# A change to a kernel

A Trainium2 kernel in raw Bass. Each change is traced through the code before it is run; then its result is given, and at the end why.

## The inputs

From the reference program:

~~~python
D_MODEL = 1024
BATCH = 1
SEQ = 256
DEPTH = 2
CTX_LEN = 256
GRID_W = 64
EPS = 1e-6
MLA_HEADS = 4
MLA_Q_RANK = 256
MLA_KV_RANK = 128
MLA_NOPE = 64
MLA_ROPE = 32
MLA_V = 64
ROPE_BASE = 10000.0
Q_BLOCK = 128
NA_HEADS = 4
NA_DIM = 64
NA_KR = 8
NA_KC = 16
ML_HEADS = 4
ML_QK = 64
ML_V = 128
ML_CHUNK = 128
N_EXPERTS = 16
D_EXPERT = 1024
EC_FACTOR = 2
MLA_W = MLA_HEADS * MLA_V
NA_W = NA_HEADS * NA_DIM
ML_W = ML_HEADS * ML_V
IN_SIZES = (MLA_Q_RANK, MLA_KV_RANK, MLA_ROPE,
            NA_W, NA_W, NA_W,
            ML_HEADS * ML_QK, ML_HEADS * ML_QK, ML_W, ML_W, 4 * ML_HEADS,
            3 * D_MODEL)
D_IN = sum(IN_SIZES)
kernel_name = 'hybrid_mla_natten_mlstm_ecmoe_diffusion'
_drawn_inputs = setup_inputs
def setup_inputs(seed: int = 0) -> dict:
    key = jax.random.key(seed)
    ks = iter(jax.random.split(key, 32))
    nrm = lambda shape, scale: jax.random.normal(next(ks), shape, jnp.float32) * scale
    L, D = DEPTH, D_MODEL
    f_bias = jnp.linspace(3.0, 6.0, ML_HEADS)
    gate_base = jnp.concatenate([jnp.zeros(ML_HEADS), f_bias, jnp.zeros(ML_HEADS), f_bias])
    return {
        'x': nrm((BATCH, SEQ, D), 1.0),
        'c': nrm((BATCH, D), 1.0),
        'ctx': nrm((BATCH, CTX_LEN, D), 1.0),
        'c_ctx': nrm((D,), 1.0),
        'w_mod': nrm((L, D, 6 * D), 0.5 * D ** -0.5),
        'b_mod': nrm((L, 6 * D), 0.02),
        'g_pre1': 1.0 + nrm((L, D), 0.02),
        'g_post1': 1.0 + nrm((L, D), 0.02),
        'g_pre2': 1.0 + nrm((L, D), 0.02),
        'g_post2': 1.0 + nrm((L, D), 0.02),
        'w_in': nrm((L, D, D_IN), D ** -0.5),
        'g_q': 1.0 + nrm((L, MLA_Q_RANK), 0.02),
        'g_kv': 1.0 + nrm((L, MLA_KV_RANK), 0.02),
        'w_uq': nrm((L, MLA_Q_RANK, MLA_HEADS, MLA_NOPE + MLA_ROPE), MLA_Q_RANK ** -0.5),
        'w_ukv': nrm((L, MLA_KV_RANK, MLA_HEADS, MLA_NOPE + MLA_V), MLA_KV_RANK ** -0.5),
        'rpb': nrm((L, NA_HEADS, 2 * NA_KR - 1, 2 * NA_KC - 1), 0.1),
        'b_ml_gates': gate_base + nrm((L, 4 * ML_HEADS), 0.1),
        'g_ml': 1.0 + nrm((L, ML_W), 0.02),
        'w_br_mla': nrm((L, MLA_W, D), MLA_W ** -0.5),
        'w_br_na': nrm((L, NA_W, D), NA_W ** -0.5),
        'w_br_ml': nrm((L, ML_W, D), ML_W ** -0.5),
        'w_out': nrm((L, D, D), D ** -0.5),
        'w_router': nrm((L, D, N_EXPERTS), D ** -0.5),
        'w_e1': nrm((L, N_EXPERTS, D, D_EXPERT), D ** -0.5),
        'w_e3': nrm((L, N_EXPERTS, D, D_EXPERT), D ** -0.5),
        'w_e2': nrm((L, N_EXPERTS, D_EXPERT, D), D_EXPERT ** -0.5),
    }
def setup_inputs(seed=0):
    import zlib
    import numpy as np
    out = dict(_drawn_inputs(seed))
    spreads = {}
    factors = {'g_post2': 3.091, 'g_q': 7.716, 'g_kv': 2.715, 'rpb': 5.281}
    for name, (base, spread) in spreads.items():
        noise = np.random.default_rng([zlib.crc32(name.encode()), seed]).standard_normal(out[name].shape)
        drawn = base * np.exp(spread * noise) if base else spread * noise
        out[name] = jnp.asarray(drawn.astype(out[name].dtype))
    for name, factor in factors.items():
        out[name] = (out[name] * factor).astype(out[name].dtype)
    return out
~~~

## The kernel

This version passes the check below. Parts that the changes do not touch are left out, as marked.

~~~python
from contextlib import ExitStack
import numpy as np
import concourse.bass as bass
from concourse import mybir
F32 = mybir.dt.float32
ALU = mybir.AluOpType
ACT = mybir.ActivationFunctionType
AX = mybir.AxisListType
P = 128
D = 1024
KD = D // P
CTX = 256
SEQ = 256
T = CTX + SEQ
# ... lines 15 to 25 left out
N_EXP = 16
CAP = 32
GROUP = P // CAP
SLOTS = 7
SLOT = 2048
# ... lines 31 to 37 stand in the diff
    nf = ROPE // 4
    inv = (np.float32(10000.0) ** (-np.arange(nf, dtype=np.float32) / np.float32(nf))).astype(np.float32)
# ... lines 40 to 46 left out
        self.streams = [0, 1] if n == 0 else [1]
# ... lines 48 to 52 left out
        self.units = [(kind, 2 * hp + i, t) for kind in ("mla", "na") for hp in range(HEADS // 2) for t in self.chunks
                      for i in range(2)]
# ... lines 55 to 59 left out
LAYER0 = dict(
# ... lines 61 to 66 left out
    attn_v=UNITS0 // 2, attn_o=UNITS0 // 2, weight_sums=52, products=91, part_copied=54, gate_added=48, token_sums=4, mg_sig=24, mg_branch=24, mg_used=24, merged=KD,
# ... lines 68 to 70 left out
    hid_ready=N_EXP, hid_tr=N_EXP, hidT_ready=N_EXP, y_taken=N_EXP + 1, y_parts=1,
    scattered=32, ya_added=25, post2_squared=5,
# ... lines 73 to 83 stand in the diff
    loads = [("modcols", q, k) for q in range(2) for k in range(KD)] if layer == 0 else []
    for c, ks in zip((C_MQ, C_MK, C_MV, C_MV + BLK, C_NQ, C_NK, C_NV), FIRST_SUMMED[layer]):
# ... lines 86 to 89 left out
        loads += [("mod", *MOD_GROUPS[FIRST_GROUP[layer]], k) for k in ks]
# ... lines 91 to 113 left out
def _assign_banks():
    turn = 0
# ... lines 116 to 127 left out
        same = [i for i, c in enumerate(PROJECTION_BANK) if c == b]
# ... lines 129 to 135 left out
GROUPS = N_EXP // GROUP
# ... lines 137 to 146 left out
    _n += len(ring_loads(_l)) + len(EXPERT_LOADS)
SPARE = [{3: "gains", 26: "ctx_rows", 14: "yg", 17: "xst1", 20: "ya0", 23: "ya1", 56: "mix0", 72: "mix1", 88: "mix2", 104: "mix3", 120: "held", 136: "mixer_consts",
# ... lines 149 to 158 stand in the diff
            slot = name
            if name is None:
                slot, turn = turn % SLOTS, turn + 1
            count[slot] = count.get(slot, 0) + 1
            PREVIOUS.append(last.get(slot))
            last[slot] = len(SLOT_OF)
            SLOT_OF.append(slot)
            USE.append(count[slot])
# ... lines 167 to 169 left out
EARLY, BLOCKS = 4, 13
# ... lines 171 to 191 left out
def ended(l, i):
    first = early_products(l, i) if i else 0
    return [divmod(p, 7) for p in range(7 * EARLY) if first <= 4 * p + 3 < early_products(l, i + 1)]
def branch_bank(u):
    return 3 + u % 2
def max_load(layer, u):
    return BASE[layer] + ring_loads(layer).index(("max", layer, u // 4))
def issue_order(l):
    order = [(w, None) for w in weight_loads(l)]
    experts = [(("expert", l, *a), j) for j, a in enumerate(EXPERT_LOADS)]
    def pick(js):
# ... lines 203 to 212 stand in the diff
def backbone(nc, x, c, ctx, c_ctx, w_mod, b_mod, g_pre1, g_post1, g_pre2, g_post2, w_in, g_q, g_kv, w_uq, w_ukv,
             rpb, b_ml_gates, g_ml, w_br_mla, w_br_na, w_br_ml, w_out, w_router, w_e1, w_e3, w_e2, rope, out):
    with ExitStack() as stack:
# ... lines 216 to 218 left out
        def sem(name):
            if name not in sems:
                sems[name] = stack.enter_context(nc.semaphore(name))
            return sems[name]
        layers = [Layer(0), Layer(1)]
        X = sb("X", 4, D)
        ring = sb("ring", SLOTS, SLOT)
# ... lines 226 to 229 left out
        def gate_row(l, g):
            return row[0 if g == 2 else 2 - l]
# ... lines 232 to 247 left out
        cT = sb("cT", KD, 32)
# ... lines 249 to 251 left out
        pick = sb("pick", 2, 32)
# ... lines 253 to 257 left out
        def view(at, *dims):
            n = int(np.prod(dims))
            assert at + n <= ARENA, (at, dims)
            v = arena[:, at:at + n]
            if len(dims) == 1:
                return v
            names = "abcde"[:len(dims)]
            return v.rearrange(f"p ({' '.join(names)}) -> p {' '.join(names)}",
                               **{k: d for k, d in zip(names, dims)})
# ... lines 267 to 271 left out
        first_acc = [[view(4096, SLOT), view(6144, SLOT)], [None, ctx_acc]]
# ... lines 273 to 305 left out
        branches = [view(12304 + 4096 * b, SLOT).rearrange("p (k n) -> p k n", k=KD) for b in range(2)]
        merged = view(8192, KD, T)
        mod_acc = [view(20992, SLOT), view(18448, SLOT)]
        Ym = view(14336, 4, D)
# ... lines 310 to 316 stand in the diff
        Yg = view(12288, 2, D)
# ... lines 318 to 322 left out
        router_place = view(22016, SLOT)
# ... lines 324 to 352 left out
        ps = stack.enter_context(nc.psum_tensor("ps", [P, 8, 512], F32))
        COL_C, COL_GQ, COL_GKV, COL_GML = 0, 16, 20, 22
        def mod_col(l, vec, k, s):
            return modT[:, l, vec // 2, k % 4, 2 * (vec % 2) + k // 4, s:s + 1]
        SH1, SC1, GT1, SH2, SC2, GT2 = range(6)
        spare_slots = {"held": held[:, :], **{f"mix{i}": view(SLOT * i, SLOT) for i in range(4)},
# ... lines 359 to 369 left out
        def landed(n):
            return sem(f"weights_landed_{SLOT_OF[n]}")
        maxima = nc.dram_tensor("maxima", [2, 2 * HEADS, T], F32)
        gates1 = nc.dram_tensor("gates1", [2, 2, D], F32)
# ... lines 374 to 377 left out
        def _(sp):
# ... lines 379 to 383 left out
            def spare_free(l, name):
                if (l, name) in ((0, "ctx_rows"), (1, "xst1")):
# ... lines 386 to 393 stand in the diff
                    else:
                        sp.wait_ge(sem("mg_branch"), 24)
                elif name == "ctx_rows":
                    sp.wait_ge(sem("h1_tr"), 2 * 2)
                    sp.wait_ge(sem("mod_summed"), 5)
                elif name == "mixer_consts" and l == 0:
                    sp.wait_ge(sem("mg_branch"), 24)
                elif name == "mixer_consts":
                    sp.wait_ge(sem("roped"), before("roped", l) + 1)
# ... lines 403 to 410 stand in the diff
                    if l:
# ... lines 412 to 414 left out
                elif name in ("ya1", "gains"):
# ... lines 416 to 426 stand in the diff
                elif PREVIOUS[n] is not None:
                    sp.wait_ge(used, PREVIOUS[n] + 1)
                sp.dma_start(dst, src).then_inc(landed(n), 16)
# ... lines 430 to 442 stand in the diff
                        sp.wait_ge(sem("mg_branch"), before("mg_branch", l) + (16 if l else 24))
                        sp.wait_ge(sem("mod_summed"), 5 if l else 3)
                        for s in layers[l].streams:
                            sp.dma_start(G1[:, s, :], gates1[l, s:s + 1, :].to_broadcast([P, D])).then_inc(sem(f"gate1_landed_{s}"), 16)
                        continue
                    n = n_ring if j is None else n_expert + j
                    if kind == "branch":
                        jp = a[0]
# ... lines 451 to 460 stand in the diff
                        for k0, w in ((0, w_br_mla), (2, w_br_na), (4, w_br_ml)):
                            k1 = k0 + w.shape[1] // P
                            sp.dma_start(branches[jp % 2][:, k0:k1, :], w[lw, :, cols].rearrange("(k p) n -> p k n", p=P))\
                              .then_inc(sem(f"branch_landed_{jp % 2}"), 16)
                        continue
                    if kind == "max":
                        L, half = layers[l], a[0]
# ... lines 468 to 497 left out
            for n_out, (s, cols) in enumerate(((0, slice(0, D)), (1, slice(0, 512)), (1, slice(512, D)))):
                sp.wait_ge(sem("x_post2"), before("x_post2", 1) + n_out + 1)
                sp.dma_start(out[0, s * P:(s + 1) * P, cols], X[:, 2 + s, cols]).then_inc(sem("out_stored"), 16)
            sp.wait_ge(sem("out_stored"), 48)
        @block.gpsimd
        def _(pool):
# ... lines 504 to 506 left out
                ins.then_inc(sem("pool_own"), 1)
                pool.wait_ge(sem("pool_own"), done[0])
# ... lines 509 to 527 left out
            def params_again():
# ... lines 529 to 531 left out
                router_load(1)
                params(1)
# ... lines 534 to 540 stand in the diff
                pool.nop().then_inc(sem("masks_again"), 1)
                params_mla_kv(1)
                pool.dma_start(rope_t[64:96, :, :], rope).then_inc(sem("rope_loaded"), 16)
            rows_loaded = [0]
            def mod_rows_load(o):
                l, g = MOD_GROUPS[o]
                if o:
                    pool.wait_ge(sem("mod_row"), o)
# ... lines 549 to 575 left out
            def mod_rows(o):
                mod_rows_load(o)
                mod_rows_wait()
# ... lines 579 to 673 left out
            def token_sums(l):
# ... lines 675 to 681 left out
                pool.tensor_tensor(S1, A21, A22, ALU.add).then_inc(sem("token_sums"), 1)
# ... lines 683 to 696 left out
            def weight_sums(l, n, which=range(4)):
# ... lines 698 to 703 left out
                for i in which:
                    o, a, b, last_read = ((t1, t2, t3, t4) if n < EARLY else (t1, t2, t4, t3))[i]
                    if n and last_read:
                        pool.wait_ge(sem("products"), product_done(l, n - 1, last_read))
                    if i:
                        pool.wait_ge(sem("weight_sums"), made + i)
                    subtract(o, a, b).then_inc(sem("weight_sums"), 1)
            def gate_sums_made(l):
# ... lines 712 to 723 stand in the diff
                pool.wait_ge(sem("mod_col"), 6 if l else 3)
                pool.wait_ge(sem("proj_ready"), pj_index(l, "q3") + 1)
                for s in layers[l].streams:
                    for kh in range(2):
                        ks = slice(4 * kh, 4 * kh + 4)
# ... lines 729 to 759 left out
        def _(pe):
# ... lines 761 to 774 left out
            def keep_clock(n, b):
                for _ in range(n):
                    pe.matmul(ps[:, b, 0:P], ident[:, :], ident[:, :], start=True, stop=True)
# ... lines 778 to 783 left out
            def mods_done(l, u):
                mods = mods_summed(l, u - 2) + mods_summed(l, u - 1)
                if mods:
                    o, k = mods[-1]
                    pe.wait_ge(sem("mod_part"), KD * (o - 1) + k + 1)
                taken[0] += len(mods)
                return len(mods)
            def mod_sum(o, acc):
                pe.wait_ge(sem("mod_part"), KD * o)
                pe.wait_ge(sem("mod_row"), o)
                streams = mod_streams(o)
                for s in streams:
                    for j in range(4):
                        mm = pe.matmul(ps[32 * j:32 * j + 32, 6, :], pick[:, s, :], acc[s][:, 512 * j:512 * j + 512],
                                       start=s == streams[0], stop=s == 1, skip_group_check=True)
                mm.then_inc(sem("mod_summed"), 1)
# ... lines 800 to 809 stand in the diff
                if q:
# ... lines 811 to 816 left out
            def mod_turn(o):
                l, g = MOD_GROUPS[o]
                src = mod_tmp[:, :] if g == 0 else gate_row(l, g)
                pe.wait_ge(sem("mod_row"), o + 1)
                if o:
                    pe.wait_ge(sem("mod_col"), o)
                for b in range(4):
                    cols = slice(128 * b, 128 * b + 128) if g == 0 else paired(b)
                    mm = transpose(ps[:, 7, 128 * b:128 * b + 128], src[:, cols], P)
                mm.then_inc(sem("mod_tr"), 1)
# ... lines 827 to 836 left out
            def first_mods(step):
                ks = FIRST_SUMMED[l][step]
                if ks:
                    pe.wait_ge(sem("mod_part"), KD * (FIRST_GROUP[l] - 1) + ks[-1] + 1)
# ... lines 841 to 863 left out
            for l, L in enumerate(layers):
# ... lines 865 to 1040 left out
                            pe.wait_ge(sem("mod_part"), KD * FIRST_GROUP[l])
# ... lines 1042 to 1097 left out
                def score(i):
                    kind, h, t = L.units[i]
# ... lines 1100 to 1108 left out
                def turn(i):
                    kind, h, t = L.units[i]
# ... lines 1111 to 1117 left out
                def values(i):
                    kind, h, t = L.units[i]
# ... lines 1120 to 1129 left out
                def gate_matmul(n, p, k, w):
# ... lines 1131 to 1134 left out
                    A, B, C = (ps[:, b, 0:L_TOKENS[l] // 2] for b in product_banks(n))
# ... lines 1136 to 1139 left out
                    if k == 0:
# ... lines 1141 to 1150 left out
                        elif name == "P6":
                            pe.wait_ge(sem("token_sums"), tokens + 2)
                            pe.wait_ge(sem("weight_sums"), sums + 2)
                            pe.wait_ge(sem("part_copied"), copied + 1)
                        elif name == "P5":
                            pe.wait_ge(sem("weight_sums"), sums + 1)
# ... lines 1157 to 1160 left out
                        elif name == "P7":
                            pe.wait_ge(sem("token_sums"), tokens + 3)
                            pe.wait_ge(sem("weight_sums"), sums + (3 if early_ else 4))
# ... lines 1164 to 1167 left out
                        else:
                            pe.wait_ge(sem("weight_sums"), sums + (4 if early_ else 3))
                            pe.wait_ge(sem("gate_added"), added + (2 if early_ else 1))
                    first = ("P1", "P2", "P5") if early_ else ("P1", "P2", "P5", "P4")
# ... lines 1172 to 1187 left out
                for i in range(nu + 2):
                    if i == 0:
                        pe.wait_ge(sem("mod_row"), FIRST_GROUP[l] + 1)
# ... lines 1191 to 1212 left out
                def branch_product(u, wb):
                    jp, m, half = u // 6, u // 2 % 3, u % 2
                    cols = slice(half * P, (half + 1) * P)
# ... lines 1216 to 1229 left out
                    mm.then_inc(sem("mg_branch"), 1)
# ... lines 1231 to 1260 left out
                for t in L.chunks:
                    for nb in range(D // BLK):
                        if t == L.chunks[-1] and nb == 2:
                            pe.wait_ge(sem("router_scaled"), l + 1)
                            pe.wait_ge(sem("mod_col"), 6 if l else 4)
# ... lines 1266 to 1320 left out
                for j in range(L.nt):
                    turn_rows(j)
                    if l and j == 0:
                        pe.wait_ge(sem("shift_taken"), l + 1)
                        keep_clock(5, 7)
                pe.wait_ge(sem("wo_taken"), before("wo_taken", l) + o)
                firsts, last = list(range(L.nt - 1)), [L.nt - 1]
                logit_parts(firsts)
# ... lines 1329 to 1342 stand in the diff
                    mm = transpose(ps[0:R, 2, c2 * P:(c2 + 1) * P],
# ... lines 1344 to 1353 left out
                def gather(g, pieces):
                    pe.wait_ge(sem("rows_scaled"), before("rows_scaled", l) + 2 * L.ns * (g + 1))
                    if g >= 2:
# ... lines 1357 to 1364 stand in the diff
                                mm = pe.matmul(ps[:, 4 + 2 * s + b, i * P:(i + 1) * P], X[:, 2 * s + c2, paired(k)],
                                               Srs[l][:, si, c2, :], start=c2 == 0, stop=c2 == 1)
                        mm.then_inc(sem("gathered"), 1)
                def turn_gates(g):
# ... lines 1369 to 1371 left out
                    last = 2 * min(g + 2, GROUPS)
                    pe.wait_ge(sem("xs_lat"), before("xs_lat", l) + last)
                    if L.ns == 2:
                        pe.wait_ge(sem("xs_ctx"), before("xs_ctx", l) + last)
# ... lines 1376 to 1434 left out
                def expert_out(e):
# ... lines 1436 to 1443 left out
                    for q in range(4):
                        w = next_slot().rearrange("p (k n) -> p k n", k=2)
                        last = e == N_EXP - 1 and q == 3
# ... lines 1447 to 1457 left out
                for e in range(N_EXP + 1):
# ... lines 1459 to 1463 left out
                    if e == N_EXP - 2:
# ... lines 1465 to 1480 stand in the diff
                    if e < N_EXP:
# ... lines 1482 to 1495 left out
        def _(act):
# ... lines 1497 to 1508 left out
            def mod_cols(o):
                l, g = MOD_GROUPS[o]
                act.wait_ge(sem("mod_tr"), o + 1)
                src = ps[:, 7, :].rearrange("p (b j r) -> p b j r", b=4, r=32)[:, :, :, 0:2]
                copy(modT[:, l, g, :, :, :], src).then_inc(sem("mod_col"), 1)
# ... lines 1514 to 1516 left out
            def h1_bank(t, b):
                act.wait_ge(sem("h1_tr"), 2 * t + b + 1)
                s_ = t // 2
# ... lines 1520 to 1546 left out
            for l, L in enumerate(layers):
                tq, nt = L.tq, L.nt
                if l == 0:
# ... lines 1550 to 1561 left out
                    for q in range(2):
# ... lines 1563 to 1569 left out
                        ins.then_inc(sem(FIRST_DONE[q] + "mod_col"), 1)
                        act.wait_ge(sem(FIRST_DONE[q] + "mod_col"), 1)
# ... lines 1572 to 1648 left out
                for j, (name, n_) in ((1, ("ckv_sum", P)), (0, ("cq_sum", Q_RANK))):
                    b = bank(l, name)
                    cols = tq if j == 0 else slice(0, T)
# ... lines 1652 to 1676 left out
                def part_copy(n, name, g0, g1):
                    if name in ("P2", "P7", "P3"):
                        return
                    A, B, C = (ps[:, b, 0:L_TOKENS[l] // 2] for b in product_banks(n))
# ... lines 1681 to 1701 left out
                act.wait_ge(sem("gate_added"), before("gate_added", l) + 3 * EARLY)
                act.wait_ge(sem("part_copied"), before("part_copied", l) + 4 * EARLY)
                for u in range(24):
# ... lines 1705 to 1720 left out
                        act.activation(s0[:, tq], s0[:, tq], ACT.Sigmoid).then_inc(sem("mg_sig"), 1)
                    else:
# ... lines 1723 to 1730 stand in the diff
                        for half in range(2):
# ... lines 1732 to 1795 left out
                for e in range(N_EXP + 1):
# ... lines 1797 to 1820 left out
                    if at == 2 and g + 1 < GROUPS and L.ns == 2:
# ... lines 1822 to 1829 stand in the diff
                    at = stat[:, 40 + L.chunks[j]:41 + L.chunks[j]]
# ... lines 1831 to 1863 left out
        def _(dve):
# ... lines 1865 to 1869 left out
            def first_mod_row(q):
                cols = slice(256 * q, 256 * q + 256)
# ... lines 1872 to 1874 left out
                dve.scalar_tensor_tensor(out=mod_tmp[:, cols], in0=mod_tmp[:, cols], scalar=one_add[:, 0:1], in1=g_row[:, cols],
                                         op0=ALU.add, op1=ALU.mult).then_inc(sem(FIRST_DONE[q] + "mod_row"), 1)
            def mod_row(o):
                l, g = MOD_GROUPS[o]
                dst = mod_tmp[:, :] if g == 0 else gate_row(l, g)
                dve.wait_ge(sem("mod_summed"), o)
                dve.wait_ge(sem("mod_rows_ready"), o + 1)
                own(dve.tensor_tensor(dst, ps[:, 6, :], b_row[:, :], ALU.add))
# ... lines 1883 to 1892 stand in the diff
                if k == 0 and o > 1:
                    dve.wait_ge(sem("mod_summed"), o - 1)
                for s in mod_streams(o):
                    if k:
                        ins = dve.scalar_tensor_tensor(out=acc[s], in0=w_slot(n), scalar=cT[:, k, s:s + 1], in1=acc[s],
# ... lines 1898 to 1916 stand in the diff
                dve.tensor_scalar(xn1[:, t, :], X[:, t, :], stat[:, t:t + 1], None, ALU.mult).then_inc(sem("n1_xn"), 1)
# ... lines 1918 to 1920 left out
            def h1_bank(t, b):
                dve.wait_ge(sem("h1_tr"), 2 * t + b + 1)
                s_ = t // 2
# ... lines 1924 to 1929 left out
            for l, L in enumerate(layers):
                tq, nt = L.tq, L.nt
                if l == 0:
# ... lines 1933 to 1940 left out
                    for q in range(2):
# ... lines 1942 to 1944 left out
                        dve.wait_ge(sem(FIRST_DONE[q] + "mod_col"), 1)
# ... lines 1946 to 1980 left out
                def exponents(u):
# ... lines 1982 to 1987 left out
                    for s in range(4):
# ... lines 1989 to 1991 left out
                        dve.scalar_tensor_tensor(out=E[u % 2][:, s, t0 * P:t1 * P], in0=nm[:, t0 * P - L.t0:t1 * P - L.t0],
                                                 scalar=gcol[:, s, r:r + 1], in1=mask[:, m:m + (t1 - t0) * P],
                                                 op0=ALU.add, op1=ALU.min).then_inc(sem("e1_ready"), 1)
# ... lines 1995 to 2010 left out
                def head_out(u):
                    h, d = L.pairs[u]
                    r = 32 * d + h
                    for pi in range(nt // 2):
# ... lines 2015 to 2024 left out
                        for ti in range(2):
# ... lines 2026 to 2028 left out
                            else:
                                ins = dve.scalar_tensor_tensor(out=hh, in0=b[:, ti, 0:ML_V], scalar=stat[:, 48 + ti:49 + ti],
                                                               in1=hh, op0=ALU.mult, op1=ALU.add)
# ... lines 2032 to 2036 left out
                exponents(0)
# ... lines 2038 to 2044 stand in the diff
                        mod_part(1, 6 + u)
# ... lines 2046 to 2085 left out
                dve.tensor_tensor(ql, ql, qrt[64:96, :, :], ALU.add).then_inc(sem("roped"), 1)
                def row_max(i):
                    kind, h, t = L.units[i]
# ... lines 2089 to 2103 left out
                def head(i):
                    kind, h, t = L.units[i]
# ... lines 2106 to 2111 left out
                def gate_add(n, quarter, g0, g1):
                    A, B, C = (ps[:, b, 0:L_TOKENS[l] // 2] for b in product_banks(n))
                    early_ = n < EARLY
                    last, src, dst, copied = dict(C11=("P2", B, g0[:, half1], 1), C12=("P3", C, g1[:, half1], 2 if early_ else 3),
                                                  C22=("P7", A, g1[:, half2], 3), C21=("P7", A, g0[:, half2], 4))[quarter]
                    dve.wait_ge(sem("products"), product_done(l, n, last))
                    dve.wait_ge(sem("part_copied"), copied_before(l, n) + copied)
                    dve.tensor_tensor(dst, src, dst, ALU.add).then_inc(sem("gate_added"), 1)
# ... lines 2120 to 2137 left out
                def gated(u):
# ... lines 2139 to 2142 left out
                    dve.wait_ge(sem("mg_branch"), before("mg_branch", l) + u + 1)
                    branch = ps[:, branch_bank(u), tq]
                    if m == 0:
                        dve.tensor_tensor(dst, sg[:, tq], branch, ALU.mult).then_inc(sem("mg_used"), 1)
                    else:
                        dve.tensor_tensor(sg[:, tq], sg[:, tq], branch, ALU.mult).then_inc(sem("mg_used"), 1)
                        dve.wait_ge(sem("mg_used"), before("mg_used", l) + u + 1)
                        ins = dve.tensor_tensor(dst, dst, sg[:, tq], ALU.add)
                        if m == 2:
                            ins.then_inc(sem("merged"), 1)
# ... lines 2153 to 2160 stand in the diff
                for u in range(0, 24, 2):
                    if u < 6:
                        for v in (u, u + 1):
                            gated(v)
                            mods(v)
                        for h in range(2, HEADS) if u == 0 else ():
                            dve.wait_ge(sem("part_copied"), before("part_copied", l) + 4 * EARLY + h - 1)
# ... lines 2168 to 2184 left out
                def post1(j, t):
# ... lines 2186 to 2188 left out
                    for nb in range(4):
                        o = 4 * j + nb
                        cols = slice(nb * BLK, (nb + 1) * BLK)
                        if nb == 3 and j == nt - 1:
                            dve.wait_ge(sem("shift_ready"), l + 1)
                            dve.tensor_reduce(shl[:, 0:ns, :], ps[:, 6, 0:P * ns].rearrange("p (s k e) -> p s e k", s=ns, k=KD),
                                              AX.X, ALU.add).then_inc(sem("shift_taken"), 1)
# ... lines 2196 to 2199 left out
                        dve.tensor_tensor(Ym[:, t, cols], ps[:, o % 6, 0:BLK], G1[:, s, cols], ALU.mult).then_inc(sem("wo_taken"), 1)
                    dve.wait_ge(sem("wo_taken"), before("wo_taken", l) + 4 * (j + 1))
                    dve.wait_ge(sem("post1_rstd"), before("post1_rstd", l) + j + 1)
                    if j == nt - 1:
                        dve.scalar_tensor_tensor(out=X[:, t, 0:512], in0=Ym[:, t, 0:512], scalar=stat[:, 40 + t:41 + t],
                                                 in1=X[:, t, 0:512], op0=ALU.mult, op1=ALU.add).then_inc(sem("x_half"), 1)
                    rest = slice(512 if j == nt - 1 else 0, D)
                    dve.scalar_tensor_tensor(out=X[:, t, rest], in0=Ym[:, t, rest], scalar=stat[:, 40 + t:41 + t], in1=X[:, t, rest],
                                             op0=ALU.mult, op1=ALU.add).then_inc(sem("x_post1"), 1)
                    dve.wait_ge(sem("x_post1"), before("x_post1", l) + j + 1)
                def parts_taken(js, n):
                    cols = slice(L.chunks[js[0]] * P, (L.chunks[js[-1]] + 1) * P)
                    dve.wait_ge(sem("logit_parts"), before("logit_parts", l) + n)
                    dve.tensor_copy(lgT[:, cols], ps[:, parts_bank(L, js[-1]), cols]).then_inc(sem("lgT_ready"), 1)
                R = N_EXP * ns
                lgs, af = lg[:, 0:2 * ns, :], aff[:, 0:2 * ns, :]
                def logits_of(j):
                    t = L.chunks[j]
                    si = L.streams.index(t // 2)
                    a = t % 2 * ns + si
                    dve.wait_ge(sem("logits"), before("logits", l) + (2 if j == nt - 1 else 1))
                    dve.wait_ge(sem("n2_rstd"), before("n2_rstd", l) + j + 1)
                    dve.scalar_tensor_tensor(out=lg[:, a, :], in0=ps[:, parts_bank(L, j) + 1, a * N_EXP:(a + 1) * N_EXP],
# ... lines 2223 to 2231 stand in the diff
                    rows_turned(j)
                parts_taken(list(range(nt - 1)), 1)
# ... lines 2234 to 2241 left out
                dve.tensor_tensor(lgs, lgs, per_token(52), ALU.add).then_inc(sem("lg_shift"), 1)
                dve.wait_ge(sem("lg_exp"), before("lg_exp", l) + 1)
# ... lines 2244 to 2251 stand in the diff
                    own(dve.max(top8[0:R, :], left))
                    own(dve.match_replace(wk[(r + 1) % 2][0:R, :], top8[0:R, :], left, -1.0))
                own(dve.tensor_scalar(msk[0:R, :], wk[0][0:R, :], 0.0, None, ALU.is_lt))
                own(dve.tensor_tensor_scan(out=affT[0:R, :], data0=ones[0:R, 0:1].to_broadcast([R, SEQ]), data1=msk[0:R, :],
                                           initial=0.0, op0=ALU.mult, op1=ALU.add))
# ... lines 2257 to 2260 left out
                def one_hot(g):
# ... lines 2262 to 2264 left out
                    for si in range(ns):
                        for c2 in range(2):
                            at = si * N_EXP + GROUP * g
                            pm = (pmT if g else ranks)[:, c2, at:at + GROUP].rearrange("p (e j) -> p e j", j=1).to_broadcast([P, GROUP, CAP])
                            dve.tensor_tensor(hots[l][:, si, c2, :].rearrange("p (e j) -> p e j", e=GROUP), io, pm, ALU.is_equal)\
# ... lines 2270 to 2277 stand in the diff
                        b, i = divmod(k, 4)
                        if i == 0:
                            dve.wait_ge(sem("gathered"), gathered_by(L, g, b, ns - 1))
                        ins = dve.tensor_scalar(XSTs[l][g % 2][:, k, :, (ns - 1) * CAP:ns * CAP],
                                                ps[:, 6 + b, i * P:(i + 1) * P].rearrange("p (e j) -> p e j", e=GROUP),
                                                mod_col(l, SC2, k, 1), mod_col(l, SH2, k, 1), ALU.mult, ALU.add)
                        if i == 3:
                            ins.then_inc(sem("xs_lat"), 1)
                def scatter_add(g):
                    for o in range(NB_):
# ... lines 2288 to 2290 left out
                        dve.tensor_tensor(y, y, ps[:, 4 + o % 4, :], ALU.add).then_inc(sem("ya_added"), 1)
# ... lines 2292 to 2329 left out
                def scaled_halves(j):
# ... lines 2331 to 2333 left out
                    for half in range(2):
                        dve.wait_ge(sem("post2_squared"), before("post2_squared", l) + 2 * j + half + 1)
                        cols = slice(half * 512, half * 512 + 512)
                        own(dve.tensor_tensor(Ya[:, t, cols], ps[:, final_bank(L, 2 * j + half), :], G2s[l][:, t // 2, cols], ALU.mult))
                def residual(j):
                    t = L.chunks[j]
                    dve.wait_ge(sem("post2_rstd"), before("post2_rstd", l) + j + 1)
                    for cols in (slice(0, 512), slice(512, D)) if t == 3 and l else (slice(0, D),):
                        dve.scalar_tensor_tensor(out=X[:, t, cols], in0=Ya[:, t, cols], scalar=stat[:, 40 + t:41 + t], in1=X[:, t, cols],
                                                 op0=ALU.mult, op1=ALU.add).then_inc(sem("x_post2"), 1)
# ... lines 2344 to 2349 left out
                if l == 0:
# ... lines 2351 to 2359 left out
                    diagonal(2)
                    diagonal(3)
# ... lines 2362 to 2368 stand in the diff
    return ((2, 6) if L.nt == 2 else (4, 6, 0, 4))[j]
# ... lines 2370 to 2374 left out
def gather_pieces(L, g):
    order = [(b, si) for b in range(2) for si in range(L.ns)] if g == 0 else [(b, si) for si in reversed(range(L.ns)) for b in range(2)]
# ... lines 2377 to 2418 left out
~~~

## The check

Each version is built for the chip and then run in the instruction-level simulator with its race detector on. The run must end, and the outputs must be finite and agree with the reference within bounds. A version can fail by a data race, a semaphore race, a deadlock, NaN or inf, wrong values, a read of memory that it has not written, or a refusal by the build. The simulator fills memory that was never written with NaN and refuses most reads of bytes that still belong to an earlier tile. The race detector takes semaphore waits and drains, with what follows from them, as order. Queue order serves between TensorE's matmuls and transposes, except in the row-tile case below; on another engine it does not order a compute instruction's write after an earlier compute instruction's read, whatever the distance. It also counts as data races, when nothing orders them, two engines on one PSUM bank and 32-partition quadrant, reads included; two matmuls from different row tiles of one tiling mode into one bank and quadrant; and two Pool instructions in which different Q7 cores both read or both write the same 16 partitions, the cores being counted from each operand's start partition. A wait on an engine's compute instruction covers its earlier compute instructions. Most reads of SBUF or PSUM bytes last written under another tensor's name are refused, padding included.

## Change 1, to the kernel above

~~~diff
--- before.py
+++ after.py
@@ -31,7 +31,7 @@
 BLK = SLOT // KD
 C_CQ, C_CKV, C_NQ, C_NK, C_NV = 0, 256, 416, 672, 928
 C_MQ, C_MK, C_MV, C_MO, C_MG, C_BG = 1184, 1440, 1696, 2208, 2720, 2736
-MOD_GROUPS = [(l, g) for l in range(2) for g in range(3)]
+MOD_GROUPS = [(0, 0), (0, 1), (0, 2), (1, 0), (1, 2), (1, 1)]
 def rope_table():
     t = np.arange(SEQ)
     pos = np.stack([t // GRID_W, t % GRID_W], 0).astype(np.float32)
@@ -73,11 +73,11 @@
 )
 def before(name, l):
     return LAYER0[name] * l
-SUMMED = [{2: 6, 3: 15}, {}]
-FIRST_GROUP = (1, 5)
+SUMMED = [{2: range(6, 14), 3: range(15, 23)}, {5: range(1, 17, 2)}]
+FIRST_GROUP = (1, 4)
 FIRST_SUMMED = [[(0, 1), (), (2,), (3, 4, 5), (6, 7), (), ()], [(), (0, 1, 2), (3, 4), (5,), (6, 7), (), ()]]
 def mods_summed(l, u):
-    return [(o, u - first) for o, first in SUMMED[l].items() if first <= u < first + KD]
+    return [(o, units.index(u)) for o, units in SUMMED[l].items() if u in units]
 HALVES = (range(4), range(4, 8))
 FIRST_DONE = ("first_", "")
 def weight_loads(layer):
@@ -149,10 +149,10 @@
           40: "old_rows", 152: "params"},
          {2: "ctx_rows", 5: "mixer_consts", 8: "old_rows", 11: "ya0", 14: "mix0", 17: "yg", 20: "mix1", 23: "mix2",
           26: "mix3", 29: "merged_end", 32: "ya1", 35: "gains", 38: "held", 41: "params", 44: "xst1"}]
-SPARE_ORDER = [[120, 56, 72, 88, 104, 20, 136], [23, 3, 14, 17, 152, 40, 26], [2, 5, 38, 8, 11], [14, 20, 23, 26], [29, 32, 17, 35, 41, 44]]
+SPARE_ORDER = [[120, 56, 72, 88, 104, 20, 136], [23, 3, 14, 17, 152, 40, 26], [5, 38, 2, 8, 11], [14, 20, 23, 26], [29, 32, 17, 35, 41, 44]]
 SLOT_OF, PREVIOUS, USE = [], [], []
 def _assign_slots():
-    turn, last, count = 0, {}, {f"mix{i}": 2 for i in range(4)}
+    turn, last, count = 0, {}, {}
     for l in range(2):
         spare = [None] * len(ring_loads(l)) + [SPARE[l].get(j) for j in range(len(EXPERT_LOADS))]
         for name in spare:
@@ -203,10 +203,11 @@
         return [experts[j] for j in js]
     ring = [e for e in experts if e[1] not in SPARE[l]]
     if l == 0:
-        mods = [(("mod4", l, k), None) for k in range(KD)]
-        order += mods[:4] + [(("gate1", l), None)] + ring[:3] + mods[4:] + pick(SPARE_ORDER[0]) + ring[3:7] + pick(SPARE_ORDER[1]) + ring[7:]
+        order += ring[:1] + [(("gate1", l), None)] + ring[1:3] + pick(SPARE_ORDER[0]) + ring[3:7] + pick(SPARE_ORDER[1]) + ring[7:]
         return order
-    return order[:-4] + pick(SPARE_ORDER[2][:3]) + order[-4:] + [(("gate1", l), None)] + pick(SPARE_ORDER[2][3:]) + ring[:3] + pick(SPARE_ORDER[3]) + \
+    at = order.index((("branch", l, 0), None))
+    return order[:at] + pick(SPARE_ORDER[2][:2]) + order[at:] + ring[:1] + pick(SPARE_ORDER[2][2:3]) + [(("gate1_row", l), None)] + \
+        pick(SPARE_ORDER[2][3:4]) + ring[1:2] + [(("gate1", l), None)] + ring[2:3] + pick(SPARE_ORDER[2][4:]) + pick(SPARE_ORDER[3]) + \
         ring[3:7] + pick(SPARE_ORDER[4]) + ring[7:]
 def expert_load(l, e, m, q):
     return BASE[l] + len(ring_loads(l)) + EXPERT_LOADS.index((e, m, q))
@@ -310,7 +311,6 @@
         G1 = view(18432, 2, D)
         junk_y = view(12288, D)
         hots, Srs, Sgs = ([view(20480 + 512 * b, 2, 2, P), view(19200 + 256 * b, 1, 2, P)] for b in range(3))
-        mod4_acc = [view(at, 512) for at in (13312, 13824, 21504, 22912)]
         XTs = [view(8192, 4, KD, P), view(6144, 4, KD, P)]
         XSTs = [[view(8192 + 2048 * b, KD, GROUP, 64) for b in range(2)],
                 [view(8192 + 1024 * b, KD, GROUP, 32) for b in range(2)]]
@@ -386,8 +386,6 @@
                     sp.wait_ge(sem("choice_tr"), before("choice_tr", l) + 2)
                 elif name[:3] == "mix" and name[3:].isdigit():
                     sp.wait_ge(sem("mg_branch"), before("mg_branch", l) + 24)
-                    if l == 0:
-                        sp.wait_ge(sem("mod_part"), 3 * KD + 4 + int(name[3:]) + 1)
                 elif name == "held":
                     if l:
                         sp.wait_ge(used, expert_load(0, *EXPERT_LOADS[120]) + 1)
@@ -403,8 +401,6 @@
                     sp.wait_ge(sem("proj_ready"), pj_index(l, "v3") + 1)
                 elif name == "old_rows":
                     sp.wait_ge(sem("mod_tr"), 6 if l else 4)
-                    if l == 0:
-                        sp.wait_ge(sem("mod_row"), 5)
                 elif name == "params":
                     sp.wait_ge(sem("logit_parts"), before("logit_parts", l) + 2)
                 elif name == "ya0":
@@ -416,11 +412,15 @@
                     sp.wait_ge(sem("x_post1"), before("x_post1", l) + layers[l].nt)
                 elif name == "yg":
                     sp.wait_ge(sem("n2_rstd"), before("n2_rstd", l) + layers[l].nt)
-                    sp.wait_ge(sem("mod_summed"), 4)
                 elif name == "xst1":
                     sp.wait_ge(sem("logit_parts"), before("logit_parts", l) + 2)
                 else:
                     sp.wait_ge(sem("wo_ready"), before("wo_ready", l) + 4 * layers[l].nt)
+            def gate1_row(l):
+                sp.wait_ge(sem("mod_row"), 6 if l else 2)
+                for s in layers[l].streams:
+                    sp.dma_start(gates1[l, s].rearrange("(h n) -> h n", h=2), gate_row(l, 1)[s:s + 33:32, :])\
+                        .then_inc(sem("gates1_stored"), 16)
             def load(n, dst, src):
                 if isinstance(SLOT_OF[n], str):
                     spare_free(0 if n < BASE[1] else 1, SLOT_OF[n])
@@ -430,13 +430,8 @@
             for l in range(2):
                 n_ring, n_expert = BASE[l], BASE[l] + len(ring_loads(l))
                 for (kind, lw, *a), j in issue_order(l):
-                    if kind == "mod4":
-                        sp.wait_ge(sem("mg_branch"), 24)
-                        if a[0] >= 4:
-                            sp.wait_ge(sem("mod_part"), 3 * KD + a[0] - 3)
-                        g = MOD_GROUPS[4][1]
-                        sp.dma_start(spare_slots[f"mix{a[0] % 4}"], w_mod[1, a[0] * P:(a[0] + 1) * P, g * SLOT:(g + 1) * SLOT])\
-                            .then_inc(sem(f"weights_landed_mix{a[0] % 4}"), 16)
+                    if kind == "gate1_row":
+                        gate1_row(l)
                         continue
                     if kind == "gate1":
                         sp.wait_ge(sem("gates1_stored"), 48 if l else 32)
@@ -451,10 +446,8 @@
                         if jp < 2:
                             sp.wait_ge(sem("attn_score"), before("attn_score", l) + len(layers[l].units) // 2 + 1)
                         if jp == 0:
-                            sp.wait_ge(sem("mod_row"), 5 if l else 2)
-                            for s in layers[l].streams:
-                                sp.dma_start(gates1[l, s].rearrange("(h n) -> h n", h=2), gate_row(l, 1)[s:s + 33:32, :])\
-                                    .then_inc(sem("gates1_stored"), 16)
+                            if l == 0:
+                                gate1_row(0)
                         else:
                             sp.wait_ge(sem("mg_branch"), before("mg_branch", l) + 6 * (jp - 1))
                         cols = slice(jp * BLK, (jp + 1) * BLK)
@@ -534,7 +527,7 @@
                 params_mla(1)
                 own(pool.memset(b_row, 0.0))
                 own(pool.memset(g_row, 1.0))
-                mod_rows(5)
+                mod_rows(4)
             def consts_again():
                 pool.wait_ge(used, expert_load(0, *EXPERT_LOADS[136]) + 1)
                 masks()
@@ -712,12 +705,14 @@
                 token_sums(l)
                 for n in range(1, BLOCKS):
                     if n == EARLY:
+                        if l:
+                            pool.wait_ge(sem("weight_sums"), before("weight_sums", l) + 4 * EARLY)
+                            mod_rows(5)
                         pool.wait_ge(sem("attn_v"), before("attn_v", l) + len(layers[l].units) // 2)
                     weight_sums(l, n)
                     if l == 0 and n == 9:
                         mod_rows(3)
             gate_sums_made(0)
-            mod_rows(4)
             def router_weights(l):
                 pool.wait_ge(sem("mg_branch"), before("mg_branch", l) + 24)
                 pool.wait_ge(sem("router_loaded"), 64 * (l + 1))
@@ -800,10 +795,10 @@
             def merge_mods(l, u):
                 if u == 7:
                     mod_turn(FIRST_GROUP[l])
-                for o, first in SUMMED[l].items():
-                    if u == first + KD:
-                        mod_sum(o, mod_acc)
-                    if u == first + KD + 2:
+                for o, units in SUMMED[l].items():
+                    if u == units[-1] + 1:
+                        mod_sum(o, first_acc[1] if l else mod_acc)
+                    if u == units[-1] + 3:
                         mod_turn(o)
             def first_mod_turn(q):
                 pe.wait_ge(sem(FIRST_DONE[q] + "mod_row"), 1)
@@ -1329,14 +1324,7 @@
                 logit_parts(last)
                 logit_sums(firsts)
                 logit_sums(last)
-                if l:
-                    keep_clock(5, 7)
-                else:
-                    pe.wait_ge(sem("mod_part"), 4 * KD)
-                    pe.wait_ge(sem("mod_row"), 4)
-                    for j in range(4):
-                        mm = pe.matmul(ps[32 * j:32 * j + 32, 6, :], pick[:, 1, :], mod4_acc[j], start=True, stop=True)
-                    mm.then_inc(sem("mod_summed"), 1)
+                keep_clock(5, 7 if l else 1)
                 R = N_EXP * L.ns
                 pe.wait_ge(sem("choice_ready"), before("choice_ready", l) + 1)
                 for c2 in range(2):
@@ -1357,8 +1345,6 @@
                         pe.wait_ge(sem("ya_added"), before("ya_added", l) + 1 + NB_ * (g - 1))
                     for b, si in pieces:
                         s = L.streams[si]
-                        if l == 0 and g == 0 and s:
-                            pe.wait_ge(sem("mod_row"), 5)
                         for i in range(4):
                             k = 4 * b + i
                             for c2 in range(2):
@@ -1465,16 +1451,12 @@
                         pe.wait_ge(sem("ya_added"), before("ya_added", l) + 1 + NB_ * (GROUPS - 1))
                         spread_gate2()
                     if at == 1 and g:
-                        if l == 0 and g == 1:
-                            pe.wait_ge(sem("mod_col"), 5)
                         scatter(g - 1)
                     pieces = gather_pieces(L, g + 1)
                     if at == 2 and g + 1 < GROUPS:
                         gather(g + 1, pieces[1:2])
                     if at == 3 and g + 1 < GROUPS:
                         turn_gates(g)
-                        if l == 0 and g == 0:
-                            mod_turn(4)
                     if e == N_EXP - 1:
                         pe.wait_ge(sem("gt_ready"), before("gt_ready", l) + GROUPS)
                         sums_into_banks((0,))
@@ -1723,8 +1705,8 @@
                         act.activation(s0[:, tq], s0[:, tq], ACT.Sigmoid).then_inc(sem("mg_sig"), 1)
                     if u == 8:
                         mod_cols(FIRST_GROUP[l])
-                    if l == 0 and u == 17:
-                        mod_cols(2)
+                    if u == (19 if l else 17):
+                        mod_cols(5 if l else 2)
                 exp_ln()
                 def gate2_taken(G):
                     for si, s in enumerate(L.streams):
@@ -1822,8 +1804,6 @@
                         gathered_ctx(g + 1)
                     if at == 3 and g + 1 < GROUPS:
                         gates_turned(g)
-                        if l == 0 and g == 0:
-                            mod_cols(4)
                 def post_last(j):
                     act.wait_ge(sem("scattered"), before("scattered", l) + 4 * L.ns * (GROUPS - 1) + 2 * (j + 1))
                     b = final_bank(L, 2 * j)
@@ -1883,10 +1863,10 @@
                 dve.scalar_tensor_tensor(out=dst, in0=dst, scalar=one_add[:, g:g + 1], in1=g_row[:, :],
                                          op0=ALU.add, op1=ALU.mult).then_inc(sem("mod_row"), 1)
             def mod_part(o, k):
-                lw = 1 if o == 5 else 0
+                lw = 1 if o >= 4 else 0
                 n = BASE[lw] + ring_loads(lw).index(("mod", *MOD_GROUPS[o], k))
                 done_ = KD * (o - 1) + k
-                acc = first_acc[lw] if o in FIRST_GROUP else mod_acc
+                acc = first_acc[lw] if o in (1, 4, 5) else mod_acc
                 dve.wait_ge(landed(n), 16 * USE[n])
                 if done_:
                     dve.wait_ge(sem("mod_part"), done_)
@@ -1898,19 +1878,6 @@
                                                        op0=ALU.mult, op1=ALU.add)
                     else:
                         ins = dve.tensor_scalar(acc[s], w_slot(n), cT[:, k, s:s + 1], None, ALU.mult)
-                ins.then_inc(sem("mod_part"), 1)
-            def mod4_part(k):
-                s_ = f"mix{k % 4}"
-                w = spare_slots[s_]
-                dve.wait_ge(sem(f"weights_landed_{s_}"), 16 * (k // 4 + 1))
-                dve.wait_ge(sem("mod_part"), 3 * KD + k)
-                for j in range(4):
-                    cols = slice(512 * j, 512 * j + 512)
-                    if k:
-                        ins = dve.scalar_tensor_tensor(out=mod4_acc[j], in0=w[:, cols], scalar=cT[:, k, 1:2], in1=mod4_acc[j],
-                                                       op0=ALU.mult, op1=ALU.add)
-                    else:
-                        ins = dve.tensor_scalar(mod4_acc[j], w[:, cols], cT[:, k, 1:2], None, ALU.mult)
                 ins.then_inc(sem("mod_part"), 1)
             def norm_rows(t):
                 dve.wait_ge(sem("n1_rstd"), t + 1)
@@ -2038,7 +2005,7 @@
                 exponents(1)
                 if l:
                     for k in range(5, 8):
-                        mod_part(5, k)
+                        mod_part(FIRST_GROUP[1], k)
                 for u in range(np_):
                     weigh(u)
                     if l == 0 and u < 2:
@@ -2153,8 +2120,8 @@
                             dve.wait_ge(sem("merged"), before("merged", l) + 2 * jp + half + 1)
                         else:
                             own(ins)
-                    if l == 0 and u == 15:
-                        mod_row(2)
+                    if u == (17 if l else 15):
+                        mod_row(5 if l else 2)
                 def mods(u):
                     for o, k in mods_summed(l, u):
                         mod_part(o, k)
@@ -2223,9 +2190,6 @@
                                              scalar=stat[:, t:t + 1], in1=shl[:, si, :],
                                              op0=ALU.mult, op1=ALU.add).then_inc(sem("logits_used"), 1)
                 for j, t in enumerate(L.chunks[:-1]):
-                    if l == 0:
-                        for k in ((0, 1, 2, 3), (4, 5), (6, 7))[j]:
-                            mod4_part(k)
                     post1(j, t)
                 post1(nt - 1, L.chunks[-1])
                 for j in range(0 if l else 1, nt):
@@ -2244,8 +2208,6 @@
                 own(dve.tensor_reduce(stat[:, 56:56 + 2 * ns], lgs, AX.X, ALU.add))
                 own(dve.reciprocal(stat[:, 60:60 + 2 * ns], stat[:, 56:56 + 2 * ns]))
                 dve.tensor_tensor(af, lgs, per_token(60), ALU.mult).then_inc(sem("choice_ready"), 1)
-                if l == 0:
-                    dve.wait_ge(sem("mod_summed"), 4)
                 dve.wait_ge(sem("choice_tr"), before("choice_tr", l) + 1)
                 for r in range(CAP // 8):
                     left = wk[r % 2][0:R, :] if r else ps[0:R, 2, 0:SEQ]
@@ -2270,8 +2232,6 @@
                                 .then_inc(sem("hot_ready"), 1)
                 one_hot(0)
                 own(dve.tensor_copy(pmT[:, :, 0:R], ranks[:, :, 0:R]))
-                if l == 0:
-                    mod_row(4)
                 NW, NB_ = L.NW, 4 * ns
                 def gathered_lat(g):
                     for k in range(KD):
@@ -2362,7 +2322,7 @@
                     h1_bank(2, 0)
                     h1_bank(3, 0)
 def mod_streams(o):
-    return (1,) if o == 5 else (0, 1)
+    return (1,) if o >= 4 else (0, 1)
 def post_bank(t):
     return (4, 6, 0, 2)[t]
 def turned_bank(L, j):
~~~

### Trace

1. Hunks in order.
- `MOD_GROUPS` swaps its last two entries: index 4 is (1,2), index 5 is (1,1).
- `SUMMED` holds ranges; layer 1 gets `{5: range(1, 17, 2)}`. `FIRST_GROUP` becomes (1, 4). `mods_summed` indexes into the range.
- `SPARE_ORDER[2]`, the `count` seed for the mix slots and `issue_order` change: the mod4 loads go, layer 1's store of gates1 becomes a `gate1_row` entry, mixer_consts and held move before branch 0.
- `mod4_acc` goes; the spare waits for mix, old_rows and yg lose their mod4 terms.
- SP: `gate1_row(l)` waits `mod_row` 6 or 2.
- Pool: `mod_rows(4)` in `params_again`, `mod_rows(5)` inside layer 1's gate sums; `mod_rows(4)` of layer 0 goes.
- PE: `merge_mods` sums o=5 from `first_acc[1]`; layer 0's mod4 sum in bank 6 becomes `keep_clock(5, 1)`; waits on `mod_row` 5 and `mod_col` 5 go, with `mod_turn(4)`.
- ACT: `mod_cols(5)` at u=19 of layer 1; `mod_cols(4)` of layer 0 goes.
- DVE: `mod_part` takes o=4 and 5 through `first_acc[1]`; `mod_row(5)` at u=17; mod4 code goes; `mod_streams` is (1,) for o>=4.

2. Does layer 0 keep its schedule? Group 2 has u=6..13, so `units[-1] + 1` is 14 and `units[-1] + 3` is 16; before, 6+8=14 and 16. Group 3 ends at 22, giving 23 and 25, again equal to 15+8 and 15+10. `units.index(u)` equals `u - first`. Unchanged.

3. Does the `mod_part` count still run without a gap? `done_ = KD * (o - 1) + k`. Group 3 ends at 24. Removed mod4 parts had carried 24 to 32 in layer 0. Now o=4 does: k=0 waits 24, k=7 ends at 32; the PE line `pe.wait_ge(sem("mod_part"), KD * FIRST_GROUP[l])` asks 32. o=5 then starts at `done_`=32 and ends at 40, and `mod_sum(5)` asks 40. `first_mods` asks `KD * 3 + ks[-1] + 1`, 25 upward. The counts meet.

4. The accumulator is shared by groups 4 and 5: could part (5,0) overwrite it while the PE reads it for sum 4? `if k == 0 and o > 1: dve.wait_ge(sem("mod_summed"), o - 1)` asks 4, raised by the last matmul of sum 4. No overlap. Both groups have stream 1 only, so the `None` in `first_acc[1]` is never touched, and `start=s == streams[0]` is true at s=1: the bits of bank 6 are cleared, as the Trainium skill asks of the first matmul in a group.

5. Who else takes those bytes? The layer-1 spare `ctx_rows` waits `h1_tr` 4 and `mod_summed` 5. Five now falls at u=16 of layer 1, after all reads of the accumulator. The definition of `ctx_acc` is left out; the printed wait fits its later last use.

6. Layer 1's chain by hand. DVE parts k=0 at u=1, k=3 at u=7, k=7 at u=15. `mods_done` at u=3 covers units 1 and 2 and waits 33; at u=17 it covers 15 and 16 and waits 40. `mod_sum(5)` at u=16 waits `mod_part` 40 and `mod_row` 5. DVE's `mod_row(5)` at gated unit 17 waits `mod_summed` 5 and `mod_rows_ready` 6. PE `mod_turn(5)` at u=18 waits `mod_row` 6 and `mod_col` 5, the latter from ACT at u=8. ACT `mod_cols(5)` at u=19 waits `mod_tr` 6. Does a wait turn back on itself? Gated 17 needs products up to 17, which the PE issues before u=18, and sigmoids up to 17, which ACT issues before u=19. Branch banks are 3 and 4 by parity, so product 18 hangs on gated 16. The chain runs forward only.

7. Bias rows. `mod_rows(4)` waits `mod_row` 4, met after group 3. `mod_rows(5)` waits `mod_row` 5, at n=EARLY in Pool's layer 1. The PE's attention loop waits `mod_row` `FIRST_GROUP[l] + 1` = 5 at i=0, so DVE is to make row 4 ahead of that; the call itself is in left-out lines. The Pool's preceding wait, `before + 4 * EARLY`, counts four sums for each of blocks 0..3, all already issued. It can be met.

8. A new transition: `g_row` goes from g=2 to g=1, which needs the SH2 half back at 1. The loader's body is left out. The passing order already had g=0 followed by g=1, where the SC1 half would need the same reset, so a reset keyed on g is consistent; nothing printed contradicts it.

9. Gate rows. `gate_row(1, 2)` is `row[0]`, written by `mod_row(4)` where group 5 wrote before; `gate_row(1, 1)` is `row[1]`, written at u=17. `gate1_row(1)` waits `mod_row` 6 and stores one stream: 32 + 16 = 48, the value `gate1` asks. The reader of `gates1` therefore follows a full DMA count.

10. The wait before G1 of layer 1 is filled asks only 16 branch products, while `branches[1]` spans 16400..18448 and G1 begins at 18432. Is there an overlap? Stream 1 alone is loaded, at 19456..20480. Clear. Layer 0 fills both streams but waits `mg_branch` 24. `mod_acc[1]`, 18448..20496, has last sum 3, and the wait there is `mod_summed` 3.

11. SP order in layer 1: ring[0], ctx_rows (`mod_summed` 5), gate1_row (`mod_row` 6), old_rows (`mod_tr` 6), ring[1], gate1. The `mod_summed`, `mod_row` and `mod_tr` waits are fed by merge units up to 18, whose mod and branch weights stand earlier in `order[at:]`. G1 is first needed in `post1`, later. No cycle appears.

12. Mixer_consts and held now precede branch 0. Their waits are `roped`, `proj_ready` for v3, and layer 0's expert load 120; all are raised by loads in `order[:at]`. No stall. Could a reader of these bytes follow? DVE's `exponents` and the last `roped` precede the waited count; the full layout is left out, so this place stays a small risk.

13. Removed waits. Mix slots: the mod4 DMAs are gone, so `count` starting at 0 matches `16 * USE[n]`. Yg at 12288..14336 held mod4_acc at 13312 and 13824; those are gone. Old_rows in layer 0 keeps `mod_tr` 4, after `mod_row(3)` has read the bias rows. `gather` bank 6 lost its `mod_row` 5 wait together with the DVE read it guarded. `choice_tr` lost only `mod_summed` 4.

14. Bank 1 in layer 0: `keep_clock(5, 1)` writes `ps[:, 1, 0:P]`. Output tiles use `o % 6`; PE waits `wo_taken` before `logit_parts`. Turned rows of j=2 sit in bank 0 and, as a pair, bank 1, and the firsts' logits need them evacuated. `parts_bank` is left out; a logit bank equal to 1 would collide with DVE's `logits_of`. No printed line puts logits there.

15. Consumers of columns: Pool waits `mod_col` 6 in layer 1 and 3 in layer 0; PE's shift waits 6 or 4. Layer 0's SC2 is group 2, third count. These need all of layer 1's groups, whatever their order, so the swap is harmless.

16. Forecast: a pass is likelier. The riskiest new access is the reuse of `ctx_acc` for group 5, closed by `dve.wait_ge(sem("mod_summed"), o - 1)` and the `ctx_rows` wait on 5. The residue is a bank-1 conflict or early spare load, both in left-out lines, which would be data races.

Verdict before the run: it passes the check (chance of passing: 72 in 100).

### Result

The version passed the check. It also gave the right result on a Trainium2 chip.

## Why change 1 passed

A near version failed with a data race:

~~~text
RaceCondition: Serialization hazard (Pool instruction with Q7 core 4 writing SBUF partitions 64-79 then Pool instruction with Q7 core 0 writing SBUF partitions 64-79): the earlier instruction is Pool instruction #242 and engine Pool is only synchronized with Pool instructions through #241 when the current instruction issues; two Q7 cores both reading, or both writing, the same 16 SBUF partitions at the same time can corrupt data and hang the Pool engine (seen on trn2 hardware). Make the Pool engine wait for the earlier instruction's completion before it issues the current one.
Earlier instruction:
[cut]
~~~

From that version to this one:

~~~diff
--- before.py
+++ after.py
@@ -707,4 +707,5 @@
                     if n == EARLY:
                         if l:
+                            pool.wait_ge(sem("weight_sums"), before("weight_sums", l) + 4 * EARLY)
                             mod_rows(5)
                         pool.wait_ge(sem("attn_v"), before("attn_v", l) + len(layers[l].units) // 2)
~~~

The easiest place to break is Pool's block boundary in layer 1, where `mod_rows(5)` now runs between the weight sums of block 3 and block 4. In the sum loop the wait precedes each sum of a block but its first: `if i:` then `pool.wait_ge(sem("weight_sums"), made + i)`. So the last sum of block 3 is issued with no wait on it inside the loop. The added line, `pool.wait_ge(sem("weight_sums"), before("weight_sums", l) + 4 * EARLY)`, asks for all 16 sums of blocks 0 to 3 before any Pool instruction of `mod_rows(5)`.

The near version lacks only that line. Its message says Pool was synchronized only through #241 when a later instruction issued, and that core 4 and then core 0 wrote partitions 64-79. Likely #242 is block 3's last sum, with an output starting at partition 0, and the later one a Pool write in `mod_rows(5)` whose operand starts at partition 64, since cores are counted from the operand's start; the cut text does not name them and that body is left out.

The deciding rule comes from the message and the check's text: two Q7 cores must not write the same 16 partitions unordered. The GPSIMD page agrees that consecutive Pool instructions are no barrier between cores. The accumulator reuse is closed by `mod_summed` 4, as printed.

The trace in hindsight. Step 7 met the deciding line but took it only as a wait that "can be met"; it never asked which Pool instructions the line keeps apart, so the real risk was not closed. Step 16 put the riskiest access at `ctx_acc` instead.

Step 3 is false in "25 upward": the first non-empty entry of `FIRST_SUMMED[1]` is `(0, 1, 2)`, so `ks[-1]` is 2 and `first_mods` asks 27 first. The counts still meet.

Step 12 is false in "all are raised by loads in `order[:at]`": held's wait is `expert_load(0, *EXPERT_LOADS[120]) + 1`, a layer 0 load. Step 12's "`exponents` and the last `roped` precede the waited count" is unshown.

Steps 5, 7, 8, 12 and 14 rested on left-out lines. The pass settles for the simulator the bank-1 doubt of step 14, the early spare loads of step 12 and the `g_row` reset of step 8.

To carry over. When a Pool routine is inserted after a loop whose waits stand before each instruction, check that the loop's last instruction is waited on before the routine's first, since operands with different start partitions can put different Q7 cores on the same 16 partitions.
